# A change to a kernel

A Trainium2 kernel in raw Bass. Each change is traced through the code before it is run; then its result is given, and at the end why.

## The inputs

From the reference program:

~~~python
D_MODEL = 1024
BATCH = 1
SEQ = 512
DEPTH = 2
DEC_BATCH = 8
DEC_SEQ = 8
PAST_LEN = 4096
PAGE_SIZE = 128
N_MIXERS = 2
N_A_LAYERS = (DEPTH + 1) // 2
N_B_LAYERS = DEPTH // 2
HEAD_SIZE = 64
RWKV_HEADS = D_MODEL // HEAD_SIZE
DECAY_LORA = 64
AAA_LORA = 64
GATE_LORA = 128
GN_EPS = 6.4e-4
CONV_WIDTH = 31
LN_EPS = 1e-5
N_KEYS = 128
N_EXPERTS = N_KEYS * N_KEYS
PEER_HEADS = 8
PEER_TOPK = 16
PEER_DQ = 256
PEER_DK_HALF = PEER_DQ // 2
PEER_BLOCK = 128
RMS_EPS = 1e-6
kernel_name = "rwkv7_conformerconv_peer_hybrid_step"
_drawn_inputs = setup_inputs
def setup_inputs(seed: int = 0) -> dict:
    key = jax.random.key(seed)
    ks = iter(jax.random.split(key, 64))
    f32 = jnp.float32
    nrm = lambda shape, scale: jax.random.normal(next(ks), shape, f32) * scale
    D, A, Bn = D_MODEL, N_A_LAYERS, N_B_LAYERS
    H, N = RWKV_HEADS, HEAD_SIZE
    return {
        "x_prompt": nrm((BATCH, SEQ, D), 1.0),
        "x_sample": nrm((DEC_BATCH, DEC_SEQ, D), 1.0),
        "state_wkv": nrm((A, DEC_BATCH, H, N, N), 0.5),
        "state_shift": nrm((A, DEC_BATCH, D), 1.0),
        "state_conv": nrm((Bn, DEC_BATCH, CONV_WIDTH - 1, D), 0.5),
        "rwkv_mu": jax.random.uniform(next(ks), (A, 6, D), f32),
        "rwkv_w_rkv": nrm((A, 3, D, D), D ** -0.5),
        "rwkv_w0": nrm((A, D), 0.5) - 1.0,
        "rwkv_w1": nrm((A, D, DECAY_LORA), D ** -0.5),
        "rwkv_w2": nrm((A, DECAY_LORA, D), 0.5 * DECAY_LORA ** -0.5),
        "rwkv_a0": nrm((A, D), 0.1),
        "rwkv_a1": nrm((A, D, AAA_LORA), D ** -0.5),
        "rwkv_a2": nrm((A, AAA_LORA, D), 0.5 * AAA_LORA ** -0.5),
        "rwkv_g1": nrm((A, D, GATE_LORA), D ** -0.5),
        "rwkv_g2": nrm((A, GATE_LORA, D), GATE_LORA ** -0.5),
        "rwkv_k_k": 0.85 + nrm((A, D), 0.05),
        "rwkv_k_a": 1.0 + nrm((A, D), 0.05),
        "rwkv_r_k": nrm((A, H, N), 0.1),
        "rwkv_ln_w": 1.0 + nrm((A, D), 0.05),
        "rwkv_ln_b": nrm((A, D), 0.01),
        "rwkv_w_o": nrm((A, D, D), D ** -0.5),
        "conv_w_pw1": nrm((Bn, D, 2 * D), D ** -0.5),
        "conv_b_pw1": nrm((Bn, 2 * D), 0.01),
        "conv_w_dw": nrm((Bn, CONV_WIDTH, D), CONV_WIDTH ** -0.5),
        "conv_b_dw": nrm((Bn, D), 0.01),
        "conv_ln_g": 1.0 + nrm((Bn, D), 0.05),
        "conv_ln_b": nrm((Bn, D), 0.01),
        "conv_w_pw2": nrm((Bn, D, D), D ** -0.5),
        "conv_b_pw2": nrm((Bn, D), 0.01),
        "norm_mix": 1.0 + nrm((DEPTH, D), 0.05),
        "norm_ffn": 1.0 + nrm((DEPTH, D), 0.05),
        "peer_w_q": nrm((DEPTH, D, PEER_HEADS * PEER_DQ), D ** -0.5),
        "peer_sub_keys": nrm((DEPTH, PEER_HEADS, 2, N_KEYS, PEER_DK_HALF), PEER_DK_HALF ** -0.5),
        "peer_u": nrm((DEPTH, N_EXPERTS, D), D ** -0.5),
        "peer_v": nrm((DEPTH, N_EXPERTS, D), PEER_HEADS ** -0.5),
        "norm_final": 1.0 + nrm((D,), 0.05),
    }
def setup_inputs(seed=0):
    import zlib
    import numpy as np
    out = dict(_drawn_inputs(seed))
    spreads = {}
    factors = {'rwkv_ln_b': 2.774,
     'conv_b_pw1': 4.516,
     'conv_b_dw': 3.308,
     'conv_ln_b': 4.989,
     'conv_b_pw2': 3.636}
    for name, (base, spread) in spreads.items():
        noise = np.random.default_rng([zlib.crc32(name.encode()), seed]).standard_normal(out[name].shape)
        drawn = base * np.exp(spread * noise) if base else spread * noise
        out[name] = __import__('jax').numpy.asarray(drawn.astype(out[name].dtype))
    for name, factor in factors.items():
        out[name] = (out[name] * factor).astype(out[name].dtype)
    return out
~~~

## The kernel

This version passes the check below. Parts that the changes do not touch are left out, as marked.

~~~python
import concourse.bass as bass
from concourse import mybir
from contextlib import ExitStack
import numpy as np
F32 = mybir.dt.float32
U32 = mybir.dt.uint32
ALU = mybir.AluOpType
ACT = mybir.ActivationFunctionType
AX = mybir.AxisListType
P = 128
D = 1024
C = D // P
T = 512
SB, ST = 8, 8
NS = SB * ST
N = T + NS
HALF = N // 2
NB = T // P
HD = 64
TAPS = 31
PAST = TAPS - 1
HEADS, TOPK, NKEYS = 8, 16, 128
KAPPA = float(np.exp(-0.5))
RMS_EPS, GN_EPS, LN_EPS = 1e-6, 6.4e-4, 1e-5
LEVELS = 7
# ... lines 26 to 32 left out
class Steps:
    def __init__(self, sem, names, start=0, a_pass_ahead=False):
        self.sem, self.names, self.next = sem, list(names), 0
        self.start = len(self.names) if a_pass_ahead else start
    def value(self, name, i=0):
        return i * len(self.names) + (self.start + self.names.index(name) + 1)
    def all_before(self, i):
        return i * len(self.names) + self.start
    def before(self, name, i):
        assert self.start == len(self.names)
        return i * len(self.names) + (self.names.index(name) + 1)
    def begin(self, engine):
        assert self.start and self.next == 0
        engine.sem_inc(self.sem, self.start)
    def at(self, name):
        assert self.names[self.next] == name, (name, self.names[self.next])
        self.next = (self.next + 1) % len(self.names)
        return self.sem
class Region:
    def __init__(self, tensor, at=0):
        self.tensor, self.at = tensor, at
    def cut(self, *shape, parts=P, dtype=F32):
        n = int(np.prod(shape))
        view = self.tensor[0:parts, self.at:self.at + n]
        self.at += n
        assert self.at <= self.tensor.shape[1], (self.at, self.tensor.shape)
        if dtype != F32:
            view = view.bitcast(dtype)
        if len(shape) == 2:
            view = view.rearrange("p (a b) -> p a b", b=shape[1])
        if len(shape) == 3:
            view = view.rearrange("p (a b c) -> p a b c", b=shape[1], c=shape[2])
        return view
def halves(view):
    return view.rearrange("p (a b) -> p a b", b=HALF)
def of_banks(psum, bank, parts=slice(0, P)):
    return psum[parts, bank:bank + 2, 0:HALF]
def unsq(view, axis, n):
    return view.unsqueeze(axis).to_broadcast(list(view.shape[:axis]) + [n] + list(view.shape[axis:]))
def rmsnorm(nc, K, gain, out, store=None, ahead=()):
    n = K.name()
    act_s = Steps(K.sem(f"{n}_act"), [f"square{c}" for c in range(C)] + ["root"])
    pe_s = Steps(K.sem(f"{n}_pe"), [f"summed{c}" for c in range(C)])
    dve_s = Steps(K.sem(f"{n}_dve"), [f"scaled{c}" for c in range(C)])
# ... lines 77 to 128 left out
def time_mix_inputs(nc, K, I, h, xx, xm, hid_wa, hid_g, loaded):
# ... lines 130 to 134 left out
    dve_s = Steps(K.sem(f"{n}_dve"), mixes)
    pe_s = Steps(K.sem(f"{n}_pe"), [f"used{m}_{k}" for m in (3, 4, 5) for k in range(C)])
    tmp = [K.small[:, 0:N], K.small[:, N:2 * N]]
    with nc.Block() as block:
# ... lines 139 to 144 left out
        def _(dve):
# ... lines 146 to 154 left out
            for m in (3, 4, 5):
                for k in range(C):
                    if q >= 2:
                        dve.wait_ge(pe_s.sem, q - 1)
                    dve.scalar_tensor_tensor(out=tmp[q % 2], in0=xx[:, k, :],
                                                        scalar=K.par[:, MU0 + m, k:k + 1], in1=h[:, k, :],
                                                        op0=ALU.mult, op1=ALU.add).then_inc(dve_s.at(f"mixed{m}_{k}"), 1)
# ... lines 162 to 179 left out
        def _(act):
            act.activation(new_shift[:, :, 0:1], h[:, :, T - 1:T], ACT.Copy)
            act.activation(new_shift[:, :, 1:], h[:, :, T:N].rearrange("p c (b t) -> p c b t", t=ST)[:, :, :, ST - 1],
                           ACT.Copy)
            act.drain().then_inc(rows_ready, 1)
            act.wait_ge(pe_s.sem, pe_s.value(f"used3_{C - 1}"))
            act.activation(halves(hid_wa[0:64, :]), of_banks(K.ps, 0, slice(0, 64)), ACT.Tanh)
            act.wait_ge(pe_s.sem, pe_s.value(f"used4_{C - 1}"))
            act.activation(halves(hid_wa[64:P, :]), of_banks(K.ps, 2, slice(64, P)), ACT.Copy)
            act.wait_ge(pe_s.sem, pe_s.value(f"used5_{C - 1}"))
# ... lines 190 to 198 stand in the diff
    low2 = R.cut(2, P)
    prm, ln = R.cut(NPAR), R.cut(2, 2)
# ... lines 201 to 207 stand in the diff
    g_at = R.at
    G, RB, RK = (R.cut(2, NB, P) for _ in range(3))
    g_s = [f(), f()]
# ... lines 211 to 218 stand in the diff
    sy1, sy2 = Q2.cut(2, NS, parts=NS), Q2.cut(2, NS, parts=NS)
    sr_tok, su_tok = Q2.cut(P, parts=NS), Q2.cut(P, parts=NS)
    assert Q2.at <= x_end
# ... lines 222 to 232 left out
    wl = [K.sem(f"wkv_w{j}") for j in range(3)]
    low_loaded, prm_loaded, state_loaded = (K.sem(f"wkv_{x}_loaded") for x in ("low", "prm", "state"))
    p_stored, s_stored, zeroed = (K.sem(f"wkv_{x}") for x in ("p_stored", "s_stored", "zeroed"))
    def passes(front, steps):
        names = [f"{x}.0" for x in front.split()]
        for i in range(C):
            for x in steps:
                n = i + x.startswith("+") - x.startswith("-")
# ... lines 241 to 257 stand in the diff
                  + [f"gram{x}{e}" for x in ("G", "RB", "RK") for e in range(2)]
                  + [f"XT{l}_{e}" for l in range(1, LEVELS - 2) for e in range(2)] + ["-y"]
                  + [f"XT{LEVELS - 2}_{e}" for e in range(2)] + ["-s_state"] + [f"XT{LEVELS - 1}_{e}" for e in range(2)]
                  + "s_gram state0 +logs s_X1 state1 +kf s_X2 state2 s_RT state3 +kk s_y s_exp +rk yc +factors s_prod".split()))
    pool_s = Steps(K.sem("wkv_pool"), passes("", ["s_copies"]
# ... lines 263 to 276 stand in the diff
        def _(sp):
            weight = (1, 0, 2)
            def load_state(i):
                for e in range(2):
                    q = of_head(e)
# ... lines 282 to 289 left out
            for j, m in enumerate(weight):
                sp.dma_start(K.w[j], I["w_rkv"][m]).then_inc(wl[j], 16)
            sp.wait_ge(zeroed, 1)
            load_state(0)
            for i in range(C):
                if i < C - 1:
                    for j, name in enumerate(("k1", "r1", "v1")):
                        sp.wait_ge(pe_s.sem, pe_s.value(f"{name}.{i}"))
                        sp.dma_start(K.w[j], I["w_rkv"][3 * (i + 1) + weight[j]]).then_inc(wl[j], 16)
                    sp.wait_ge(act_s.sem, act_s.value(f"k1.{i}"))
# ... lines 300 to 322 left out
        def _(pe):
            def project(n, src, j, h, name):
                for k in range(C):
                    last = pe.matmul(ps[:, 2 + h, 0:HALF], K.w[j][:, k, :], src[:, k, of_half(h)], start=k == 0, stop=k == C - 1)
                    if k == C - 1:
                        last.then_inc(pe_s.at(f"{name}{h}.{n}"), 1)
                    yield
# ... lines 330 to 352 stand in the diff
                yield
                pe.wait_ge(act_s.sem, act_s.value(f"r0.{n}"))
                norm_sums(n, 0)
                yield
                pe.wait_ge(act_s.sem, act_s.value(f"n1.{n}"))
                yield from project(n, xm[0], 1, 1, "r")
                pe.wait_ge(wl[2], n * 16 + 16)
                pe.wait_ge(act_s.sem, act_s.value(f"n0.{n}"))
                yield from project(n, xm[2], 2, 0, "v")
                pe.wait_ge(act_s.sem, act_s.value(f"r1.{n}"))
# ... lines 363 to 372 left out
            def tokens(i, name, src, bank):
                for b in range(NB):
                    last = pe.transpose(ps[:, bank, b * P:(b + 1) * P], src[:, b * P:(b + 1) * P], K.ident)
                last.then_inc(pe_s.at(f"{name}.{i}"), 1)
            for _ in front(0):
                pass
            for i in range(C):
                ahead = front(i + 1) if i < C - 1 else iter(())
                def fill(count):
                    for _ in range(count):
                        next(ahead, None)
# ... lines 384 to 388 left out
                pe.wait_ge(act_s.sem, act_s.value(f"v1.{i}"))
# ... lines 390 to 397 left out
                bank = {("G", 0): 0, ("G", 1): 1, ("RB", 0): 2, ("RB", 1): 6, ("RK", 0): 3, ("RK", 1): 7}
                for name, left, right in (("G", kt, at), ("RB", bt, rt), ("RK", kt, rt)):
# ... lines 400 to 404 left out
                    if name == "RK":
                        pe.wait_ge(act_s.sem, act_s.value(f"gram_L1.{i}"))
                    for b in range(NB):
                        t = slice(b * P, (b + 1) * P)
                        for e in range(2):
                            last = pe.matmul(ps[:, bank[name, e], t], left[of_head(e), t], right[of_head(e), t], start=True, stop=True)
# ... lines 411 to 461 stand in the diff
                        pe.wait_ge(dve_s.sem, dve_s.value(f"state{b - 1}.{i}"))
                    pe.matmul(ps[:, 0, 0:P], at[:, t], sc_state[b % 2], start=True, stop=False)
                    for e in range(2):
                        q = of_head(e)
                        last = pe.matmul(ps[:, 0, q], G[:, e, b, :], ptok[:, 2, b, q], start=False, stop=e == 1)
                    last.then_inc(pe_s.at(f"R{b}.{i}"), 1)
                def rows_U(b):
                    pe.wait_ge(act_s.sem, act_s.value(f"R{b}.{i}"))
                    if b == 0:
                        pe.wait_ge(pool_s.sem, pool_s.value(f"XT_sides.{i}"))
# ... lines 472 to 495 left out
                def sample_d(l):
                    pe.wait_ge(act_s.sem, act_s.value(f"s_y{l}.{i}"))
                    for e in range(2):
                        last = pe.matmul(ps[0:NS, 4, e * NS:(e + 1) * NS], sX[:, e, :], sy1[:, e, :], start=True, stop=True)
                    for e in range(2) if l < SLEVELS - 1 else ():
# ... lines 501 to 510 stand in the diff
                last.then_inc(pe_s.at(f"s_tok.{i}"), 1)
                for j, (left, right) in enumerate(((at, bt), (bt, at), (kt, at), (bt, rt), (kt, rt))):
                    for e in range(2):
                        q = of_head(e)
                        last = pe.matmul(ps[0:NS, 5 + e, j * NS:(j + 1) * NS], left[q, T:N], right[q, T:N],
                                         start=True, stop=True)
                        if j == 4:
                            last.then_inc(pe_s.at(f"s_gram{e}.{i}"), 1)
                fill(1)
# ... lines 520 to 526 stand in the diff
                sample_d(1)
# ... lines 528 to 542 stand in the diff
                    pe.matmul(ps[:, 5 + h, :], s_factors[:, 0:2].rearrange("p a b -> p (a b)"), s_state[:, 4 * h:4 * h + 4, :], start=True, stop=True)
                for e in range(2):
# ... lines 545 to 550 stand in the diff
                fill(3)
                pe.wait_ge(dve_s.sem, dve_s.value(f"s_RT.{i}"))
                for e in range(2):
# ... lines 554 to 560 stand in the diff
                pe.matmul(ps[:, 4, 0:NS], s_rows[NS:P, :], K.ident[NS:P, NS:P], start=True, stop=False)
                for e in range(2):
                    q = of_head(e)
                    pe.matmul(ps[q, 4, 0:NS], su_tok[:, q], sRB[:, e, :], start=False, stop=False)
                    last = pe.matmul(ps[q, 4, 0:NS], stok[0:NS, 1, q], sRK[:, e, :], start=False, stop=True)
                last.then_inc(pe_s.at(f"s_Y.{i}"), 1)
                fill(4)
# ... lines 568 to 571 left out
                last.then_inc(pe_s.at(f"mean.{i}"), 1)
# ... lines 573 to 578 left out
                last.then_inc(pe_s.at(f"s_S.{i}"), 1)
# ... lines 580 to 582 left out
                last.then_inc(pe_s.at(f"var.{i}"), 1)
        @block.scalar
        def _(act):
# ... lines 586 to 589 left out
            def key(n, h):
                act.wait_ge(pe_s.sem, pe_s.value(f"k{h}.{n}"))
                act.activation(k_s[:, of_half(h)], ps[:, 2 + h, 0:HALF], ACT.Copy)
                act.activation(sq[:, of_half(h)], ps[:, 2 + h, 0:HALF], ACT.Square, scale=prm[:, K_K:K_K + 1]).then_inc(act_s.at(f"k{h}.{n}"), 1)
            def receptance(n, h):
                act.wait_ge(pe_s.sem, pe_s.value(f"r{h}.{n}"))
                act.activation(r_s[:, of_half(h)], ps[:, 2 + h, 0:HALF], ACT.Copy).then_inc(act_s.at(f"r{h}.{n}"), 1)
# ... lines 597 to 599 left out
            def value(n, h):
                act.wait_ge(pe_s.sem, pe_s.value(f"v{h}.{n}"))
                act.activation(v_s[:, of_half(h)], ps[:, 2 + h, 0:HALF], ACT.Copy).then_inc(act_s.at(f"v{h}.{n}"), 1)
            def exps(n, part):
                if part == 0:
                    act.wait_ge(dve_s.sem, dve_s.value(f"logs.{n}"))
                    act.activation(e_pos, cum, ACT.Exp, scale=-KAPPA)
                if part == 1:
                    act.activation(e_neg, cum, ACT.Exp, scale=KAPPA)
                if part == 2:
# ... lines 610 to 619 stand in the diff
            key_norm(0, 1)
            key_norm(0, 0)
            receptance(0, 1)
            for h in range(2):
                value(0, h)
            for i in range(C):
                n, more = i + 1, i < C - 1
                act.wait_ge(pe_s.sem, pe_s.value(f"g.{i}"))
                act.activation(halves(g_s[i % 2]), of_banks(ps, 4), ACT.Copy).then_inc(act_s.at(f"g.{i}"), 1)
                for e, bank in enumerate((6, 7)):
                    act.wait_ge(pe_s.sem, pe_s.value(f"gram_L{e}.{i}"))
# ... lines 631 to 645 stand in the diff
                    act.wait_ge(pe_s.sem, pe_s.value(f"R{b}.{i}"))
                    act.activation(r_tok, ps[:, 0, 0:P], ACT.Copy).then_inc(act_s.at(f"R{b}.{i}"), 1)
                def rows_U(b):
                    act.wait_ge(pe_s.sem, pe_s.value(f"U{b}.{i}"))
                    act.activation(u_tok, ps[:, 0, P:2 * P], ACT.Copy).then_inc(act_s.at(f"U{b}.{i}"), 1)
                def sample_y(b):
                    act.wait_ge(pe_s.sem, pe_s.value(f"s_y{b}.{i}"))
                    last = act.activation(sy1, ps[0:NS, 7, 0:2 * NS].rearrange("p (e f) -> p e f", f=NS), ACT.Copy)
                    if b < SLEVELS - 1:
                        last = act.activation(sy2, ps[0:NS, 7, 2 * NS:4 * NS].rearrange("p (e f) -> p e f", f=NS), ACT.Copy)
# ... lines 656 to 670 stand in the diff
                if more:
                    key(n, 1)
                    exps(n, 0)
                sample_y(2)
                rows_R(2)
                if more:
                    exps(n, 1)
# ... lines 678 to 687 left out
                act.wait_ge(pe_s.sem, pe_s.value(f"s_U.{i}"))
                act.activation(su_tok, ps[0:NS, 7, 0:P], ACT.Copy).then_inc(act_s.at(f"s_U.{i}"), 1)
# ... lines 690 to 692 left out
                act.activation(y_s[:, 0:T], ps[:, 1, :], ACT.Copy).then_inc(act_s.at(f"Y.{i}"), 1)
# ... lines 694 to 697 left out
                act.wait_ge(pe_s.sem, pe_s.value(f"var.{i}"))
                act.activation(halves(sd), of_banks(ps, 0), ACT.Sqrt, bias=K.eps[:, 1:2], scale=1.0 / HD).then_inc(act_s.at(f"sd.{i}"), 1)
        @block.vector
        def _(dve):
            tt, ts, stt = dve.tensor_tensor, dve.tensor_scalar, dve.scalar_tensor_tensor
            dve.memset(s_state, 0.0).then_inc(zeroed, 1)
            dve.memset(XT, 0.0)
            def logs(n):
                dve.wait_ge(prm_loaded, n * 16 + 16)
                dve.tensor_copy(ln[:, n % 2], prm[:, LN_W:LN_W + 2])
                dve.wait_ge(act_s.sem, act_s.value(f"w1.{n}"))
# ... lines 709 to 719 left out
                tt(lprev, cum, sg, ALU.subtract).then_inc(dve_s.at(f"logs.{n}"), 1)
            def rated_key(n):
                dve.wait_ge(act_s.sem, act_s.value(f"k1.{n}"))
                ts(kf, av, 1.0, prm[:, K_A:K_A + 1], ALU.subtract, ALU.mult)
                dve.drain()
                stt(out=kf, in0=kf, scalar=1.0, in1=k_s, op0=ALU.add, op1=ALU.mult).then_inc(dve_s.at(f"kf.{n}"), 1)
# ... lines 726 to 728 left out
            def norm_floor(n):
                dve.wait_ge(act_s.sem, act_s.value(f"n0.{n}"))
# ... lines 731 to 735 left out
            def bonus_terms(n):
                dve.wait_ge(act_s.sem, act_s.value(f"r1.{n}"))
                stt(out=rk, in0=r_s, scalar=prm[:, R_K:R_K + 1], in1=kf, op0=ALU.mult, op1=ALU.mult).then_inc(dve_s.at(f"rk.{n}"), 1)
            def make_factors(n):
                dve.wait_ge(act_s.sem, act_s.value(f"exps.{n}"))
# ... lines 741 to 747 left out
            def new_sample_state(i):
# ... lines 749 to 751 left out
                tt(s_state, s_state, unsq(esc[:, i % 2, 3 * NB:3 * NB + SB], 2, P), ALU.mult).then_inc(dve_s.at(f"s_state.{i}"), 1)
# ... lines 753 to 781 left out
            for i in range(C):
                n, more = i + 1, i < C - 1
                behind = last_norm(i - 1) if i else iter(())
                dve.wait_ge(act_s.sem, act_s.value(f"v1.{i}"))
                dve.wait_ge(pe_s.sem, pe_s.value(f"bonus.{i}"))
                tt(halves(bon[i % 2]), of_banks(ps, 2), halves(v_s), ALU.mult).then_inc(dve_s.at(f"bonus.{i}"), 1)
                for e in range(2):
                    dve.wait_ge(pe_s.sem, pe_s.value(f"gram_LT{e}.{i}"))
                    tt(XTd[:, e], by_block(ps[:, 4 + e, 0:NB * HD]), unsq(lev(0, 1), 1, NB), ALU.mult).then_inc(dve_s.at(f"maskLT{e}.{i}"), 1)
                dve.drain()
                for e in range(2):
                    tt(XTd[:, e], XTd[:, e], unsq(K.ident2, 1, NB), ALU.add).then_inc(dve_s.at(f"level0_{e}.{i}"), 1)
                banks = {("G", 0): 0, ("G", 1): 1, ("RB", 0): 2, ("RB", 1): 6, ("RK", 0): 3, ("RK", 1): 7}
                for name, dst, mask in (("G", G, K.m_before), ("RB", RB, K.m_upto), ("RK", RK, K.m_upto)):
                    for e in range(2):
                        dve.wait_ge(pe_s.sem, pe_s.value(f"gram_{name}{e}.{i}"))
                        tt(dst[:, e], by_block(ps[:, banks[name, e], :]), unsq(mask, 1, NB), ALU.mult).then_inc(dve_s.at(f"gram{name}{e}.{i}"), 1)
                if i:
# ... lines 800 to 812 stand in the diff
                def update_state(b):
                    dve.wait_ge(pe_s.sem, pe_s.value(f"S{b}.{i}"))
# ... lines 815 to 817 left out
                    last = stt(out=state, in0=state, scalar=esc[:, i % 2, NB + b:NB + b + 1], in1=s_tmp,
                               op0=ALU.mult, op1=ALU.add)
# ... lines 820 to 835 left out
                tt(scoT, sLT, unsq(lev(1, 1)[0:NS, 0:NS], 1, 2), ALU.mult).then_inc(dve_s.at(f"s_gram.{i}"), 1)
# ... lines 837 to 839 left out
                dve.wait_ge(pe_s.sem, pe_s.value(f"s_d1.{i}"))
                tt(sXT, sXT, ps[0:NS, 4, 0:2 * NS].rearrange("p (e f) -> p e f", f=NS), ALU.add)
                tt(sX, sX, ps[0:NS, 4, 2 * NS:4 * NS].rearrange("p (e f) -> p e f", f=NS), ALU.add)
                tt(sco, sL, unsq(lev(2, 0)[0:NS, 0:NS], 1, 2), ALU.mult).then_inc(dve_s.at(f"s_X1.{i}"), 1)
# ... lines 844 to 846 left out
                dve.wait_ge(pe_s.sem, pe_s.value(f"s_d2.{i}"))
                tt(sXT, sXT, ps[0:NS, 4, 0:2 * NS].rearrange("p (e f) -> p e f", f=NS), ALU.add).then_inc(dve_s.at(f"s_X2.{i}"), 1)
                update_state(2)
                dve.wait_ge(pe_s.sem, pe_s.value(f"s_RT.{i}"))
# ... lines 851 to 856 left out
                tt(sr_tok, s_rows[0:NS, :], ps[0:NS, 4, 0:P], ALU.add).then_inc(dve_s.at(f"s_RT.{i}"), 1)
# ... lines 858 to 867 left out
                dve.wait_ge(pe_s.sem, pe_s.value(f"s_Y.{i}"))
                dve.tensor_copy(y_s[:, T:N], ps[:, 4, 0:NS]).then_inc(dve_s.at(f"s_y.{i}"), 1)
                tt(uv_exp[0:NS], unsq(su_tok, 1, SB), unsq(K.seq_of[0:NS], 2, P), ALU.mult).then_inc(dve_s.at(f"s_exp.{i}"), 1)
                if more:
                    bonus_terms(n)
                dve.wait_ge(pe_s.sem, pe_s.value(f"mean.{i}"))
                stt(out=halves(yc), in0=of_banks(ps, 0), scalar=-1.0 / HD, in1=halves(y_s),
                    op0=ALU.mult, op1=ALU.add).then_inc(dve_s.at(f"yc.{i}"), 1)
                if more:
                    make_factors(n)
                dve.wait_ge(pe_s.sem, pe_s.value(f"s_S.{i}"))
# ... lines 879 to 886 left out
        def _(pool):
            for i in range(C):
                pool.wait_ge(dve_s.sem, dve_s.value(f"factors.{i}"))
                pool.tensor_copy(s_factors, factors[:, :, T:N])
# ... lines 891 to 902 stand in the diff
                last.then_inc(pool_s.at(f"XT_sides.{i}"), 1)
class Tick:
# ... lines 905 to 909 left out
def retrieval_and_conv(nc, K, I, wo_loaded, x_back):
# ... lines 911 to 913 left out
    UNITS, WIDTH, FROM = ((0, 1), (2, 3, 4)), (256, 320), (0, 256)
# ... lines 915 to 924 left out
    R = Region(K.arena)
# ... lines 926 to 933 left out
    L = Region(K.level.rearrange("p a b -> p (a b)"))
# ... lines 935 to 942 left out
    part = R.cut(2, TOPK)
# ... lines 944 to 952 left out
    root, inv, mean = (R.cut(WIDTH[1]) for _ in range(3))
# ... lines 954 to 959 left out
    wl = [K.sem(f"w_q{j}") for j in range(2)]
# ... lines 961 to 963 left out
    ask_pe, ask_act = Steps(K.sem("ask_pe"), asked), Steps(K.sem("ask_act"), asked)
# ... lines 965 to 996 left out
    pe_b, act_b, dve_b = Steps(K.sem("bg_pe"), pe_names), Steps(K.sem("bg_act"), act_names), Steps(K.sem("bg_dve"), dve_names)
    last_out = ("n0A", "n0B", "n1A", "n1B")
    ps = K.ps
    BANK = (5, 6)
    def cols(half):
# ... lines 1002 to 1021 left out
    with nc.Block() as block:
        @block.sync
        def _(sp):
            tick = Tick()
            def load_query(q):
# ... lines 1027 to 1029 left out
                for j in range(2):
                    if q == 0:
                        sp.wait_ge(pe_b.sem, pe_b.value(f"wA.product{C - 2 + j}"))
                    sp.dma_start(K.w9[j], I["w_q"][p // 2, 2 * head + j]).then_inc(wl[j], 16)
# ... lines 1034 to 1069 left out
            def store_y(n, half, at):
                yield from tick.until(at)
                for c in range(C):
                    sp.wait_ge(dve_b.sem, dve_b.value(f"{n}.out{c}"))
                    sp.dma_start(I["o_y"][:, c, cols(half)], h[half][:, c, :]).then_inc(out_stored, 16)
# ... lines 1075 to 1114 left out
        def _(pe):
# ... lines 1116 to 1210 left out
            def conv(n, half, t):
# ... lines 1212 to 1214 left out
                part = ps[:, 5 + half, 0:2 * P]
                def project(c, at):
                    if c:
                        pe.wait_ge(dve_b.sem, dve_b.value(f"{n}.glu{c - 1}"))
                    for j, out in enumerate((ps[:, 5, 0:w], gate)):
                        if j == half and c:
                            yield from tick.until(at + 2)
                            pe.wait_ge(act_b.sem, act_b.value(f"{n}.tap_sum{c - 1}"))
                        pe.wait_ge(bl[j], 16 * (half * 12 + C // 2 + c) + 16)
                        for k in range(C):
                            yield from tick.until(at + 2 * j + k // 4)
                            last = pe.matmul(out, wb[j][:, k, :], h[half][:, k, :], start=k == 0, stop=k == C - 1)
                    last.then_inc(pe_b.at(f"{n}.projected{c}"), 1)
# ... lines 1228 to 1310 left out
        def _(act):
# ... lines 1312 to 1389 left out
            def conv(n, half, t):
                w = WIDTH[half]
                gate_in = ps[:, 5, w:2 * w] if half == 0 else ps[:, 6, 0:w]
                part = ps[:, 5 + half, 0:2 * P]
# ... lines 1394 to 1477 left out
        def _(dve):
            tt, ts, stt = dve.tensor_tensor, dve.tensor_scalar, dve.scalar_tensor_tensor
# ... lines 1480 to 1561 left out
            def linear(n, half, at, bias=None):
                for c in range(C):
# ... lines 1564 to 1568 left out
                    add = 0.0 if bias is None else K.par[:, bias, c:c + 1]
# ... lines 1570 to 1712 left out
        self.ps = ctx.enter_context(nc.psum_tensor("psum", [P, 8, 512], F32))[:, :, :]
        cut = Region(self.cst)
# ... lines 1715 to 1718 left out
        self.ident2 = cut.cut(NS)
        self.w9 = [self.wbuf[:, j * (C + 1):(j + 1) * (C + 1), :] for j in range(3)]
        self.w = [w[:, 0:C, :] for w in self.w9]
    def sem(self, name):
        return self.ctx.enter_context(self.nc.semaphore(name))
# ... lines 1724 to 1728 left out
def build(nc, I):
    with ExitStack() as ctx:
        K = Kernel(nc, ctx)
# ... lines 1732 to 1734 left out
        K.small = K.arena[:, ARENA - 4 * N:ARENA]
# ... lines 1736 to 1738 left out
        R = Region(K.arena, work)
        xm = [R.cut(C, N) for _ in range(3)]
        hid_wa, hid_g = R.cut(N), R.cut(N)
        X = Region(K.arena, R.at)
        xx = X.cut(C, N)
        K.low, K.shift, K.new_shift = X.cut(C, 2 * P), X.cut(C, SB), X.cut(C, 1 + SB)
        low_loaded = K.sem("low1_loaded")
        rmsnorm(nc, K, NMIX0, h, ahead=[(K.low, I["low1"], low_loaded), (K.shift, I["shift"], low_loaded)])
# ... lines 1747 to 1758 left out
    same = (tn // ST) == (sn // ST)
# ... lines 1760 to 1769 left out
def kernel(**inputs):
# ... lines 1771 to 1778 left out
    rows = [*a["rwkv_mu"][0], a["rwkv_w0"][0], a["rwkv_a0"][0], a["rwkv_k_k"][0], a["rwkv_k_a"][0],
# ... lines 1780 to 1814 left out
    I = {k: nc.dram_tensor(f"in_{k}", v.shape, F32, kind="ExternalInput").ap() for k, v in arrays.items()}
# ... lines 1816 to 1820 left out
    tokens = y.transpose(2, 1, 0).reshape(N, D)
# ... lines 1822 to 1829 left out
~~~

## The check

Each version is built for the chip and then run in the instruction-level simulator with its race detector on. The run must end, and the outputs must be finite and agree with the reference within bounds. A version can fail by a data race, a semaphore race, a deadlock, NaN or inf, wrong values, a read of memory that it has not written, or a refusal by the build. The simulator fills memory that was never written with NaN and refuses most reads of bytes that still belong to an earlier tile. The race detector takes semaphore waits and drains, with what follows from them, as order. Queue order serves between TensorE's matmuls and transposes, except in the row-tile case below; on another engine it does not order a compute instruction's write after an earlier compute instruction's read, whatever the distance. It also counts as data races, when nothing orders them, two engines on one PSUM bank and 32-partition quadrant, reads included; two matmuls from different row tiles of one tiling mode into one bank and quadrant; and two Pool instructions in which different Q7 cores both read or both write the same 16 partitions, the cores being counted from each operand's start partition. A wait on an engine's compute instruction covers its earlier compute instructions. Most reads of SBUF or PSUM bytes last written under another tensor's name are refused, padding included.

## Change 1, to the kernel above

~~~diff
--- before.py
+++ after.py
@@ -190,9 +190,9 @@
             act.activation(halves(hid_g), of_banks(K.ps, 4), ACT.Sigmoid)
 def wkv(nc, K, I, xm, y_out, hid_wa, hid_g, R, wo_loaded, x_back):
     f = lambda: R.cut(N)
-    dead_at = R.at
     r_s, k_s, sg, sq, kk, cum, lprev, kf = f(), f(), f(), f(), f(), f(), f(), f()
     av, v_s, nrm = f(), f(), f()
+    dead_at = R.at
     e_pos, e_neg, e_prev, factors = f(), f(), f(), R.cut(4, N)
     at, rt, bt, kt = (factors[:, j, :] for j in range(4))
     ba, rk = lprev, sq
@@ -201,7 +201,8 @@
     sc, esc = R.cut(3 * NB + SB), R.cut(2, 3 * NB + SB)
     ptok = R.cut(3, NB, P)
     l_at = R.at
-    L, L_low, X = R.cut(2, NB, HD), R.cut(2, NB, HD), R.cut(2, NB, HD)
+    L, L_low = R.cut(2, NB, HD), R.cut(2, NB, HD)
+    XY = [R.cut(2, 2 * P)]
     R.cut(3, P)
     x_end = R.at
     XT, XTd = R.cut(2, NB, P), R.cut(2, NB, HD)
@@ -211,8 +212,9 @@
     bon = [None, f()]
     state, s_state = R.cut(P), R.cut(SB, P)
     Q0 = Region(K.arena, dead_at)
-    co = [[Q0.cut(NB, HD) for _ in range(2)] for _ in range(2)]
-    y1 = [Q0.cut(NB * HD) for _ in range(2)]
+    co = [[Q0.cut(2, NB // 2, HD) for _ in range(2)] for _ in range(2)]
+    XY.append(Q0.cut(2, 2 * P))
+    assert Q0.at <= dead_at + 3 * N
     Q2 = Region(K.arena, l_at)
     stok = Q2.cut(2, P)
     sL, sLT, sX, sXT, sG, sRB, sRK, sco, scoT = (Q2.cut(2, NS, parts=NS) for _ in range(9))
@@ -241,17 +243,18 @@
                 if 0 <= n < C:
                     names.append(f"{x.lstrip('+-')}.{n}")
         return names + [f"{x[1:]}.{C - 1}" for x in steps if x.startswith("-")]
-    pe_s = Steps(K.sem("wkv_pe"), passes("wa0 wa1 k0 k1 r0 n1 n0 r1 v0 v1",
+    pe_s = Steps(K.sem("wkv_pe"), passes("k0 wa0 wa1 k1 r0 n1 n0 r1 v0 v1",
                  ["g", "bonus"] + [f"gram_{x}{e}" for x in ("L", "LT", "G", "RB", "RK") for e in range(2)]
-                 + [x for l in range(1, LEVELS) for x in (f"turn{l}_0", f"y{l}_0", f"turn{l}_1", f"y{l}_1",
-                                                         {1: "tok_v", 2: "tok_b", 3: "tok_k"}.get(l), f"dXT{l}_0", f"dXT{l}_1") if x]
-                 + "+wa0 R0 s_tok s_gram0 s_gram1 +wa1 U0 Y0 S0 +k0 s_y1 R1 s_d1 U1 Y1 S1 +k1".split()
-                 + "s_y2 R2 s_d2 U2 +r0 +n1 Y2 S2 +n0 s_RT R3 U3 +r1 s_U Y3 S3 +v0 s_Y mean +v1 s_S var".split()))
-    act_s = Steps(K.sem("wkv_act"), passes("w0 a0 w1 a1 k0 k1 exps r0 n1 n0 r1 v0 v1",
+                 + [x for l in range(1, LEVELS) for x in (f"y{l}_0", f"y{l}_1",
+                                                         {1: "tok_v", 2: "tok_b", 3: "tok_k", LEVELS - 1: "+k0"}.get(l),
+                                                         f"dXT{l}_0", f"dXT{l}_1") if x]
+                 + "R0 +wa0 s_tok s_gram0 s_gram1 +wa1 U0 Y0 S0 s_y1 R1 +k1 s_d1 U1 Y1 S1 s_y2 R2 +r0 s_d2 U2 +n1".split()
+                 + "Y2 S2 s_RT +n0 R3 U3 s_U +r1 Y3 S3 s_Y +v0 mean +v1 s_S var".split()))
+    act_s = Steps(K.sem("wkv_act"), passes("k0 w0 a0 w1 a1 k1 exps r0 n1 n0 r1 v0 v1",
                   ["g", "gram_L0", "gram_L1"]
-                  + [x for l in range(1, LEVELS) for x in (f"X{l}_0", f"y{l}_0", f"X{l}_1", f"y{l}_1",
+                  + [x for l in range(1, LEVELS) for x in (f"y{l}_0", f"y{l}_1",
                                                           {1: "tok_v", 2: "tok_b", 3: "tok_k"}.get(l)) if x]
-                  + "+w0 +a0 R0 s_tok +w1 +a1 U0 +k0 s_y1 R1 U1 +k1 s_y2 R2 U2 +exps +r0 +n1 +n0".split()
+                  + "+k0 R0 +w0 +a0 s_tok +w1 +a1 U0 s_y1 R1 U1 +k1 s_y2 R2 U2 +exps +r0 +n1 +n0".split()
                   + "R3 U3 +r1 s_U +v0 Y +v1 ysq sd".split()))
     dve_s = Steps(K.sem("wkv_dve"), passes("logs kf kk rk factors",
                   ["bonus"] + [f"{x}{e}" for x in ("maskLT", "level0_") for e in range(2)]
@@ -263,14 +266,19 @@
                    + [f"co{l}_{e}" for l in range(1, LEVELS - 1) for e in range(2)] + ["XT_sides"]))
     assert NB == 4 and SLEVELS == 3
     ps = K.ps
+    Y_AT, D_AT = P, 2 * P
     lev = lambda l, t: K.level[:, 2 * l + t, 0:HD]
     of_head = lambda e: slice(HD * e, HD * e + HD)
     of_half = lambda h: slice(h * HALF, (h + 1) * HALF)
     block_half = lambda b, j: slice(b * P + j * HD, b * P + (j + 1) * HD)
     by_block = lambda view: view.rearrange("p (b f) -> p b f", b=NB)
     def later(view, l):
+        if len(view.shape) == 3:
+            return view.rearrange("p e (g two r) -> p e g two r", two=2, r=2 ** l)[:, :, :, 1, :]
         return view.rearrange("p (g two r) -> p g two r", two=2, r=2 ** l)[:, :, 1, :]
     def packed(view, l):
+        if len(view.shape) == 3:
+            return view.rearrange("p e (g r) -> p e g r", r=2 ** l)
         return view.rearrange("p (g r) -> p g r", r=2 ** l)
     with nc.Block() as block:
         @block.sync
@@ -330,23 +338,20 @@
             def norm_sums(n, h):
                 pe.matmul(ps[:, 2 + h, 0:HALF], K.headones, sq[:, of_half(h)], start=True, stop=True).then_inc(pe_s.at(f"n{h}.{n}"), 1)
             def front(n):
+                pe.wait_ge(wl[0], n * 16 + 16)
+                if n:
+                    pe.wait_ge(dve_s.sem, dve_s.value(f"gramRK0.{n - 1}"))
+                yield from project(n, xm[1], 0, 0, "k")
                 pe.wait_ge(low_loaded, n * 16 + 16)
                 for h in range(2):
-                    if h:
-                        pe.wait_ge(act_s.sem, act_s.value(f"a0.{n}"))
-                    elif n:
-                        pe.wait_ge(act_s.sem, act_s.value(f"tok_k.{n - 1}"))
-                        pe.wait_ge(dve_s.sem, dve_s.value(f"XT{LEVELS - 1}_0.{n - 1}"))
+                    pe.wait_ge(act_s.sem, act_s.value(f"{('k0', 'a0')[h]}.{n}"))
                     pe.matmul(ps[:, 2, 0:HALF], low2[0:HD, 0, :], hid_wa[0:HD, of_half(h)], start=True, stop=True)
                     pe.matmul(ps[:, 3, 0:HALF], low2[HD:P, 0, :], hid_wa[HD:P, of_half(h)], start=True,
                               stop=True).then_inc(pe_s.at(f"wa{h}.{n}"), 1)
                     yield
-                pe.wait_ge(wl[0], n * 16 + 16)
                 pe.wait_ge(act_s.sem, act_s.value(f"a1.{n}"))
-                for h in range(2):
-                    yield from project(n, xm[1], 0, h, "k")
+                yield from project(n, xm[1], 0, 1, "k")
                 pe.wait_ge(wl[1], n * 16 + 16)
-                pe.wait_ge(act_s.sem, act_s.value(f"k0.{n}"))
                 yield from project(n, xm[0], 1, 0, "r")
                 pe.wait_ge(act_s.sem, act_s.value(f"k1.{n}"))
                 norm_sums(n, 1)
@@ -411,51 +416,49 @@
                             if b == NB - 1:
                                 last.then_inc(pe_s.at(f"gram_{name}{e}.{i}"), 1)
                 for l in range(1, LEVELS):
-                    for e in range(2):
+                    corner = l == LEVELS - 1
+                    for g in range(2):
                         if l > 1:
-                            pe.wait_ge(dve_s.sem, dve_s.value(f"XT{l - 1}_{e}.{i}"))
-                        elif e == 0:
+                            pe.wait_ge(dve_s.sem, dve_s.value(f"XT{l - 1}_{g}.{i}"))
+                        elif g == 0:
                             pe.wait_ge(dve_s.sem, dve_s.value(f"gramG1.{i}"))
-                        for b in range(NB):
-                            for j in range(2 if l < LEVELS - 1 else 1):
-                                last = pe.matmul(ps[of_head(j), 4 * e + 1, b * HD:(b + 1) * HD], XTd[of_head(j), e, b, :],
-                                                 K.ident2[of_head(j)], start=True, stop=True)
-                        last.then_inc(pe_s.at(f"turn{l}_{e}.{i}"), 1)
-                        if l < LEVELS - 1:
-                            pe.wait_ge(pool_s.sem, pool_s.value(f"co{l}_{e}.{i}"))
-                        for b in range(NB):
-                            if l < LEVELS - 1:
-                                for j in range(2):
-                                    out = ps[of_head(j), 4 * e, b * HD // 2:(b + 1) * HD // 2]
-                                    last = pe.matmul(packed(out, l), co[l % 2][e][of_head(j), b, :], later(XTd[of_head(j), e, b, :], l),
+                        for b in range(2):
+                            for e in range(2):
+                                for j in range(1 if corner else 2):
+                                    last = pe.matmul(ps[of_head(j ^ e), 4 * g + e, b * HD:(b + 1) * HD], XTd[of_head(j), e, 2 * g + b, :],
+                                                     K.ident2[of_head(j)], start=True, stop=True)
+                        if not corner:
+                            pe.wait_ge(pool_s.sem, pool_s.value(f"co{l}_{g}.{i}"))
+                        for b in range(2):
+                            for e in range(2):
+                                for j in range(0 if corner else 2):
+                                    out = ps[of_head(j ^ e), 4 * g + e, Y_AT + b * HD // 2:Y_AT + (b + 1) * HD // 2]
+                                    last = pe.matmul(packed(out, l), co[l % 2][g][of_head(j), e, b, :], later(XTd[of_head(j), e, 2 * g + b, :], l),
                                                      start=True, stop=True)
-                            else:
-                                last = pe.matmul(ps[0:HD, 4 * e, b * HD:(b + 1) * HD], L_low[HD:P, e, b, :], XTd[HD:P, e, b, :],
-                                                 start=True, stop=True)
-                        last.then_inc(pe_s.at(f"y{l}_{e}.{i}"), 1)
+                                if corner:
+                                    last = pe.matmul(ps[of_head(e), 4 * g + e, Y_AT + b * HD:Y_AT + (b + 1) * HD], L_low[HD:P, e, 2 * g + b, :],
+                                                     XTd[HD:P, e, 2 * g + b, :], start=True, stop=True)
+                        last.then_inc(pe_s.at(f"y{l}_{g}.{i}"), 1)
                     if l == 1:
-                        pe.wait_ge(dve_s.sem, dve_s.value(f"gramRK0.{i}"))
-                        tokens(i, "tok_v", v_s, 3)
+                        pe.wait_ge(dve_s.sem, dve_s.value(f"gramRB1.{i}"))
+                        tokens(i, "tok_v", v_s, 6)
                     if l == 2:
                         pe.wait_ge(dve_s.sem, dve_s.value(f"gramRK1.{i}"))
                         tokens(i, "tok_b", bt, 7)
                     if l == 3:
                         pe.wait_ge(act_s.sem, act_s.value(f"tok_v.{i}"))
-                        tokens(i, "tok_k", kt, 3)
-                    for e in range(2):
-                        pe.wait_ge(act_s.sem, act_s.value(f"y{l}_{e}.{i}"))
-                        if l == 1:
-                            pe.wait_ge(dve_s.sem, dve_s.value(f"gramRB{e}.{i}"))
-                        for b in range(NB):
-                            if l < LEVELS - 1:
-                                for j in range(2):
-                                    t = slice(b * HD // 2, (b + 1) * HD // 2)
-                                    last = pe.matmul(ps[of_head(j), 4 * e + 2, t], X[of_head(j), e, b, :], y1[e][of_head(j), t],
-                                                     start=True, stop=True)
-                            else:
-                                t = slice(b * HD, (b + 1) * HD)
-                                last = pe.matmul(ps[0:HD, 4 * e + 2, t], X[0:HD, e, b, :], y1[e][0:HD, t], start=True, stop=True)
-                        last.then_inc(pe_s.at(f"dXT{l}_{e}.{i}"), 1)
+                        tokens(i, "tok_k", kt, 6)
+                    fill((0, 0, 1, 1, 2, 2, 2)[l])
+                    for g in range(2):
+                        pe.wait_ge(act_s.sem, act_s.value(f"y{l}_{g}.{i}"))
+                        for b in range(2):
+                            for e in range(2):
+                                for j in range(1 if corner else 2):
+                                    q, width = of_head(j ^ e), HD if corner else HD // 2
+                                    last = pe.matmul(ps[of_head(j), 4 * g + e, D_AT + b * width:D_AT + (b + 1) * width],
+                                                     XY[g][q, e, b * HD:(b + 1) * HD],
+                                                     XY[g][q, e, Y_AT + b * width:Y_AT + (b + 1) * width], start=True, stop=True)
+                        last.then_inc(pe_s.at(f"dXT{l}_{g}.{i}"), 1)
                 def rows_R(b):
                     t = slice(b * P, (b + 1) * P)
                     if b:
@@ -501,10 +504,10 @@
                         last = pe.matmul(ps[0:NS, 4, (2 + e) * NS:(3 + e) * NS], sXT[:, e, :], sy2[:, e, :],
                                          start=True, stop=True)
                     last.then_inc(pe_s.at(f"s_d{l}.{i}"), 1)
-                fill(1)
                 pe.wait_ge(act_s.sem, act_s.value(f"tok_k.{i}"))
                 pe.wait_ge(dve_s.sem, dve_s.value(f"XT{LEVELS - 1}_1.{i}"))
                 rows_R(0)
+                fill(1)
                 pe.wait_ge(pool_s.sem, pool_s.value(f"s_copies.{i}"))
                 for j, src in enumerate((s_factors[:, 2:4], s_vv)):
                     last = pe.transpose(ps[:, 4, j * P:(j + 1) * P], src.rearrange("p a b -> p (a b)"), K.ident)
@@ -520,7 +523,7 @@
                 rows_U(0)
                 fill(2)
                 rows_Y_S(0)
-                fill(6)
+                fill(3)
                 sample_y(1)
                 rows_R(1)
                 fill(3)
@@ -528,15 +531,14 @@
                 rows_U(1)
                 fill(3)
                 rows_Y_S(1)
-                fill(5)
+                fill(3)
                 sample_y(2)
                 rows_R(2)
-                fill(3)
+                fill(2)
                 sample_d(2)
                 rows_U(2)
-                fill(3)
+                fill(1)
                 rows_Y_S(2)
-                fill(4)
                 pe.wait_ge(state_loaded, i * 32 + 32)
                 pe.wait_ge(dve_s.sem, dve_s.value(f"s_X2.{i}"))
                 for h in range(2):
@@ -545,6 +547,7 @@
                     q = of_head(e)
                     last = pe.matmul(ps[0:NS, 4, q], sG[:, e, :], stok[0:NS, 1, q], start=True, stop=True)
                 last.then_inc(pe_s.at(f"s_RT.{i}"), 1)
+                fill(1)
                 rows_R(3)
                 fill(3)
                 rows_U(3)
@@ -554,7 +557,7 @@
                     q = of_head(e)
                     last = pe.matmul(ps[0:NS, 7, q], sXT[:, e, :], sr_tok[:, q], start=True, stop=True)
                 last.then_inc(pe_s.at(f"s_U.{i}"), 1)
-                fill(3)
+                fill(2)
                 rows_Y_S(3)
                 fill(4)
                 pe.wait_ge(act_s.sem, act_s.value(f"s_U.{i}"))
@@ -610,10 +613,10 @@
                     act.activation(e_prev, lprev, ACT.Exp, scale=-KAPPA)
                     act.activation(esc[:, n % 2], sc, ACT.Exp, scale=-KAPPA).then_inc(act_s.at(f"exps.{n}"), 1)
             act.wait_ge(prm_loaded, 16)
+            key(0, 0)
             for h in range(2):
                 decay_and_rate(0, h)
-            for h in range(2):
-                key(0, h)
+            key(0, 1)
             for part in range(3):
                 exps(0, part)
             receptance(0, 0)
@@ -631,15 +634,15 @@
                     act.activation(L[:, e], by_block(ps[:, bank, 0:NB * HD]), ACT.Copy)
                     act.activation(L_low[HD:P, e], by_block(ps[HD:P, bank, NB * HD:2 * NB * HD]), ACT.Copy).then_inc(act_s.at(f"gram_L{e}.{i}"), 1)
                 for l in range(1, LEVELS):
-                    part = slice(0, P if l < LEVELS - 1 else HD)
-                    for e in range(2):
-                        act.wait_ge(pe_s.sem, pe_s.value(f"turn{l}_{e}.{i}"))
-                        act.activation(X[part, e], by_block(ps[part, 4 * e + 1, 0:NB * HD]), ACT.Copy).then_inc(act_s.at(f"X{l}_{e}.{i}"), 1)
-                        act.wait_ge(pe_s.sem, pe_s.value(f"y{l}_{e}.{i}"))
-                        cols = slice(0, NB * HD // 2 if l < LEVELS - 1 else NB * HD)
-                        act.activation(y1[e][part, cols], ps[part, 4 * e, cols], ACT.Copy).then_inc(act_s.at(f"y{l}_{e}.{i}"), 1)
+                    for g in range(2):
+                        act.wait_ge(pe_s.sem, pe_s.value(f"y{l}_{g}.{i}"))
+                        for e in range(2) if l == LEVELS - 1 else ():
+                            last = act.activation(XY[g][of_head(e), e], ps[of_head(e), 4 * g + e, 0:2 * P], ACT.Copy)
+                        if l < LEVELS - 1:
+                            last = act.activation(XY[g][:, :, 0:P + HD], ps[:, 4 * g:4 * g + 2, 0:P + HD], ACT.Copy)
+                        last.then_inc(act_s.at(f"y{l}_{g}.{i}"), 1)
                     if l <= 3:
-                        j, bank, name = ((2, 3, "tok_v"), (0, 7, "tok_b"), (1, 3, "tok_k"))[l - 1]
+                        j, bank, name = ((2, 6, "tok_v"), (0, 7, "tok_b"), (1, 6, "tok_k"))[l - 1]
                         act.wait_ge(pe_s.sem, pe_s.value(f"{name}.{i}"))
                         act.activation(ptok[:, j], by_block(ps[:, bank, :]), ACT.Copy).then_inc(act_s.at(f"{name}.{i}"), 1)
                 def rows_R(b):
@@ -656,15 +659,15 @@
                     last.then_inc(act_s.at(f"s_y{b}.{i}"), 1)
                 if more:
                     act.wait_ge(prm_loaded, n * 16 + 16)
+                    key(n, 0)
+                rows_R(0)
+                if more:
                     decay_and_rate(n, 0)
-                rows_R(0)
                 act.wait_ge(pe_s.sem, pe_s.value(f"s_tok.{i}"))
                 act.activation(stok, ps[:, 4, 0:2 * P].rearrange("p (j f) -> p j f", f=P), ACT.Copy).then_inc(act_s.at(f"s_tok.{i}"), 1)
                 if more:
                     decay_and_rate(n, 1)
                 rows_U(0)
-                if more:
-                    key(n, 0)
                 sample_y(1)
                 rows_R(1)
                 rows_U(1)
@@ -800,13 +803,14 @@
                     dve.wait_ge(p_stored, i * 32)
                 dve.memset(state, 0.0)
                 for l in range(1, LEVELS):
-                    for e in range(2):
-                        dve.wait_ge(pe_s.sem, pe_s.value(f"dXT{l}_{e}.{i}"))
+                    for g in range(2):
+                        dve.wait_ge(pe_s.sem, pe_s.value(f"dXT{l}_{g}.{i}"))
                         if l < LEVELS - 1:
-                            rows = later(XTd[:, e].rearrange("p b f -> p (b f)"), l)
-                            tt(rows, rows, packed(ps[:, 4 * e + 2, 0:T // 4], l), ALU.add).then_inc(dve_s.at(f"XT{l}_{e}.{i}"), 1)
+                            rows = later(XTd[:, :, 2 * g:2 * g + 2].rearrange("p e b f -> p e (b f)"), l)
+                            tt(rows, rows, packed(ps[:, 4 * g:4 * g + 2, D_AT:D_AT + HD], l), ALU.add).then_inc(dve_s.at(f"XT{l}_{g}.{i}"), 1)
                         else:
-                            dve.tensor_copy(XT[0:HD, e, :, HD:P], by_block(ps[0:HD, 4 * e + 2, 0:NB * HD])).then_inc(dve_s.at(f"XT{l}_{e}.{i}"), 1)
+                            dve.tensor_copy(XT[0:HD, :, 2 * g:2 * g + 2, HD:P], ps[0:HD, 4 * g:4 * g + 2, D_AT:D_AT + P].rearrange(
+                                "p e (b f) -> p e b f", b=2)).then_inc(dve_s.at(f"XT{l}_{g}.{i}"), 1)
                     if l < LEVELS - 1:
                         next(behind, None)
                         next(behind, None)
@@ -891,12 +895,13 @@
                 pool.wait_ge(act_s.sem, act_s.value(f"v1.{i}"))
                 pool.tensor_copy(s_vv, unsq(v_s[:, T:N], 1, 2)).then_inc(pool_s.at(f"s_copies.{i}"), 1)
                 for l in range(1, LEVELS - 1):
-                    for e in range(2):
+                    for g in range(2):
                         if l == 1:
-                            pool.wait_ge(act_s.sem, act_s.value(f"gram_L{e}.{i}"))
+                            pool.wait_ge(act_s.sem, act_s.value(f"gram_L1.{i}"))
                         if l > 2:
-                            pool.wait_ge(pe_s.sem, pe_s.value(f"y{l - 2}_{e}.{i}"))
-                        pool.tensor_tensor(co[l % 2][e], L[:, e], unsq(lev(l, 0), 1, NB), ALU.mult).then_inc(pool_s.at(f"co{l}_{e}.{i}"), 1)
+                            pool.wait_ge(pe_s.sem, pe_s.value(f"y{l - 2}_{g}.{i}"))
+                        pool.tensor_tensor(co[l % 2][g], L[:, :, 2 * g:2 * g + 2], unsq(unsq(lev(l, 0), 1, 2), 1, 2),
+                                           ALU.mult).then_inc(pool_s.at(f"co{l}_{g}.{i}"), 1)
                 pool.wait_ge(dve_s.sem, dve_s.value(f"XT{LEVELS - 2}_1.{i}"))
                 for j in range(2):
                     last = pool.tensor_copy(XT[of_head(j), :, :, of_head(j)], XTd[of_head(j)])
~~~

### Trace

1. Hunks in order.
 - wkv head: `dead_at` moves below `nrm`, so Q0 now overlays e_pos, e_neg and e_prev. `X` becomes `XY[0]`; `co` is recut and `XY[1]` comes from Q0.
 - Step names: the turn steps are dropped, k0 is moved ahead of wa0, and the `+` names are reshuffled.
 - `Y_AT, D_AT = 128, 256`, with 3-D forms of `later` and `packed`.
 - front: k0 is first and waits gramRK0.
 - Level loop: groups g of two blocks, both heads, in banks 4g+e. Turn takes columns 0:128, y 128:256, dXT 256:384. tok_v and tok_k move to bank 6. A `fill` is added inside the levels.
 - PE fills in the sample and state section are re-counted.
 - ACT: one copy per (l, g) into XY; key(n,0) is moved.
 - DVE: XTd and XT updates per g.
 - Pool: `co` per g.

2. Step order. Do the `fill` counts meet the name lists, since `at` asserts? front's units are k0 8, wa0 1, wa1 1, k1 8, r0 8, n1 1, n0 1, r1 8, v0 8. Level fills for l = 1..6 are 0,1,1,2,2,2, a sum of 8. So k0 increments in level 6, between y6_1 and dXT6_0, where the list has `"+k0"`.
 After R0, fill(1) gives wa0; after s_gram1, fill(1) gives wa1. Then 2+3+3 completes k1 after R1 and before s_d1. Next 3+3+2 completes r0 after R2, fill(1) gives n1 after U2, and fill(1) gives n0 after s_RT. Then 3+3+2 completes r1 after s_U, and 4+4 completes v0 after s_Y. All agree with the list.
 v1 then needs eight units from left-out lines around `mean`; those lines are not visible, so nothing rests on them. The ACT names `+k0 R0 +w0 +a0 s_tok +w1 +a1 U0 s_y1 R1 U1 +k1` match the moved calls.

3. Buffers. Four `co` cuts of 256 plus XY[1] of 512 make 1536, and 3N is 1728, so the assert holds. Do they clash with e_pos, e_neg and e_prev? Pool first waits `factors.{i}`, after which the exponentials are used up. The next exps(n,0) comes after ACT has waited for y6 and R1 of this pass, so PE has read co and XY[1] by then. XY[0] is 512 elements, the size X had; the later offsets stay. These close.

4. Are XY reads all of written bytes? In levels 1–5 ACT writes `XY[g][:, :, 0:P + HD]`, columns 0:192, on all partitions. dXT reads 0:128 as weights and 128:192 as moving. At l = 6 ACT writes `XY[g][of_head(e), e]`, 256 columns, and dXT reads q = of_head(0^e), the same partitions. In PSUM the turn and y fill 0:256 of of_head(e). Closed by the copy with `0:2 * P`.

5. Waits that went with turn. PE overwrites bank 4g+e at level l after `XT{l - 1}_{g}`, and DVE reached that after dXT{l-1}_g, which itself followed ACT's y copy. ACT reads after y, and dXT waits for ACT's y. So ACT, DVE and PE take turns on banks 4g and 4g+1. At l = 1, gramG1 covers G in banks 0 and 1, and maskLT in banks 4 and 5 before it. tok_v in bank 6 waits gramRB1; tok_k waits ACT's tok_v. k0 in bank 2 waits gramRK0, which also covers the earlier RB0. No gap between engines appears.

6. Matmuls inside one bank. Previously turn wrote bank 4e+1, y bank 4e and dXT bank 4e+2. Now all three share bank 4g+e. Do different row tiles meet there? The row tile follows the start partition of the operands; all have K = 64 and M = 64.
 Levels 1–5: turn has row of_head(j) and output of_head(j^e). For e=0, upper outputs come from the upper row tile and lower from the lower. For e=1 they are crossed. y has the same pairing. dXT reads q = of_head(j^e) and writes of_head(j): e=0 straight, e=1 crossed. Each bank half always has one row tile, so these levels close.

7. Corner, l = 6, g = 0. The turn, with j = 0 only, writes `ps[of_head(j ^ e), 4 * g + e, b * HD:(b + 1) * HD]` from `XTd[of_head(j), e, 2 * g + b, :]`. For e=0 that is bank 0, partitions 0–63, from row tile 0. For e=1 it is bank 1, partitions 64–127, from row tile 0.
 The y writes `ps[of_head(e), 4 * g + e, Y_AT + b * HD:Y_AT + (b + 1) * HD]` from `L_low[HD:P, e, 2 * g + b, :]` and `XTd[HD:P, ...]`, which is row tile 64. For e=0 it lands in bank 0, partitions 0–63; for e=1 in bank 1, partitions 64–127. These are the very bank halves turn just wrote.

8. Does anything order them? Between the two groups stands only `if not corner: pe.wait_ge(pool_s.sem, ...)`, skipped here. The turn increment is gone and no drain appears. The four turn matmuls and four y matmuls follow each other directly on PE. Queue order does not serve across row tiles of one tiling mode in one bank and quadrant, in the check's rules.
 Disjoint columns (0:128 against 128:256) do not help: the Trainium skill's PSUM page says different row tiles may not access one bank at the same time and that software must synchronise them, and reports a collision for two row tiles of one tiling mode in one bank and quadrant.
 Are they one mode? Both stationary operands are 64 by 64, with outputs of 64 partitions, so yes. The pair recurs for g = 1 in banks 4 and 5, and in every pass i.

9. Corner dXT: row tile of_head(e), output partitions 0–63, bank 4g+e. It follows ACT's y copy, whose wait covers the earlier PE writes, so it is ordered. The fault stays confined to turn against y.

10. Other operands. DVE's `later` gives [128, 2, g, r], and `packed(ps[:, 4 * g:4 * g + 2, D_AT:D_AT + HD], l)` gives the same shape: at l = 5, g = 1 and r = 32. That makes one PSUM input and one SBUF input. Pool touches SBUF only, with 4-D patterns of [128,2,2,64]. Each matmul output stays within one bank. No refusal or cycle shows.

11. Weighing. The arithmetic of the regrouping holds, and step counts fit as far as the lines show. The corner level puts two unordered row tiles of one mode into one bank and quadrants, on every schedule. The forecast is a data race, met in the first pass at level 6.

Verdict before the run: it fails with a data race (chance of passing: 4 in 100).

### Result

The version failed with a data race.

~~~text
PsumBankConflict: PSUM bank conflict (core 0): PE WRITE(psum) and the earlier PE WRITE(psum) both use PSUM bank 0, partitions 0-31, and nothing orders them: the earlier instruction is PE instruction #447 and engine PE is only synchronized with PE instructions through #436. PSUM collision: two Tensor Engine matmuls from different row tiles (stationary operands at SBUF partitions 0 and 64, tiling mode 64x64) write the same PSUM bank quadrant (partitions 0-63 and 0-63) without ordering. The PE array runs different row tiles of one tiling mode concurrently; on trn2 this is NRT error 1004 (PSUM_COLLISION) at 4 or more fp32 columns per matmul and silently wrong sums at 1-2 columns.
Prior Instruction I-948 :  PE Matmult out=[dt.float32@psum_set+64:[[4096, 64], [1, 64]]] in=[dt.float32@cst_set+1368:[[1432, 64], [1, 64]], dt.float32@arena_set+34871:[[41450, 64], [1, 64]]] start_tensor_calc=True stop_tensor_calc=True tile_size=(64, 64) tile_position=(0, 0) 
Current Instruction I-950 :  PE Matmult out=[dt.float32@psum_set+128:[[4096, 64], [1, 64]]] in=[dt.float32@arena_set+2687607:[[41450, 64], [1, 64]], dt.float32@arena_set+2685175:[[41450, 64], [1, 64]]] start_tensor_calc=True stop_tensor_calc=True tile_size=(64, 64) tile_position=(64, 0) 
~~~

## Trying a fix

Steps 7 and 8 found it: I-948 is the corner turn (row tile 0, column 64), I-950 the first y (row tile 64, column 128), both in bank 0, partitions 0-63. Swapping y's two banks separates the row tiles by partitions; ACT's corner copy must follow.

~~~diff
--- before.py
+++ after.py
@@ -437,5 +437,5 @@
                                                      start=True, stop=True)
                                 if corner:
-                                    last = pe.matmul(ps[of_head(e), 4 * g + e, Y_AT + b * HD:Y_AT + (b + 1) * HD], L_low[HD:P, e, 2 * g + b, :],
+                                    last = pe.matmul(ps[of_head(e), 4 * g + 1 - e, Y_AT + b * HD:Y_AT + (b + 1) * HD], L_low[HD:P, e, 2 * g + b, :],
                                                      XTd[HD:P, e, 2 * g + b, :], start=True, stop=True)
                         last.then_inc(pe_s.at(f"y{l}_{g}.{i}"), 1)
@@ -638,5 +638,6 @@
                         act.wait_ge(pe_s.sem, pe_s.value(f"y{l}_{g}.{i}"))
                         for e in range(2) if l == LEVELS - 1 else ():
-                            last = act.activation(XY[g][of_head(e), e], ps[of_head(e), 4 * g + e, 0:2 * P], ACT.Copy)
+                            act.activation(XY[g][of_head(e), e, 0:Y_AT], ps[of_head(e), 4 * g + e, 0:Y_AT], ACT.Copy)
+                            last = act.activation(XY[g][of_head(e), e, Y_AT:D_AT], ps[of_head(e), 4 * g + 1 - e, Y_AT:D_AT], ACT.Copy)
                         if l < LEVELS - 1:
                             last = act.activation(XY[g][:, :, 0:P + HD], ps[:, 4 * g:4 * g + 2, 0:P + HD], ACT.Copy)
~~~

In bank 4g, turn keeps partitions 0-63 and y of head 1 takes 64-127; in bank 4g+1 the halves are reversed. No quadrant meets both row tiles. The same XY bytes are filled, and the last copy's increment covers all four, so counts and space stay. The remaining risk is a fault after level 6, which the stopped run could not show, above all the earlier k0 writes beside left-out lines. A pass is likelier than not. Chance of passing: 77 in 100.

The patched version passed the check.

The run confirms, for the check, the bank swap with ACT's split copy in all passes, and with them the fill counts and new buffers; it was not run on a chip. The patch cures the fault: unlike row tiles now write disjoint quadrants, with no wait added. It gives up ACT's single corner copy per head: two replace it, four per group. The other corner matmuls, the `dXT` ones, needed no mending.

## Why change 1 failed

The rule that decides the case, on the PSUM skill page and in the check, is that two row tiles of one tiling mode may not write one bank and quadrant unordered; separate columns do not help.

Before the change, turn wrote bank `4 * e + 1` and y bank `4 * e`, so the corner's unlike row tiles never shared a bank. On a chip the page measures error 1004 at four or more fp32 columns, and these matmuls have 64.

The trace in hindsight. Steps 7 and 8 decided it. The skipped Pool wait would not have ordered the pair, since Pool's `co` does not follow the turn.

Step 10 is false in one number: "at l = 5, g = 1 and r = 32". Two blocks of 64 give 128 elements, so the group dimension is 128 / 64 = 2. The PSUM side is 64 / 32 = 2, so the shapes still agree. Step 1's "one copy per (l, g) into XY" fails at the corner level, where the failing version makes two, one per head, as step 4 has it.

Step 3's "after which the exponentials are used up" rests on lines of `make_factors` that are left out.

The failing run showed the race at g = 0 and stopped there, before g = 1 and the later passes. The patched version ran through them and leaves the fill counts and buffers of steps 2 and 3 as the change had them.

To carry over. When matmuls that used separate PSUM banks are merged into one, list the row tile (stationary start partition), bank and quadrants of each, taking special iterations such as a corner level separately, and where unlike row tiles of one tiling mode share a bank and quadrant, look for a wait that orders them.
